# A change to a kernel

A Trainium2 kernel in Tile. Each change is traced through the code before it is run; then its result is given, and at the end why.

## The inputs

From the reference program:

~~~python
D_MODEL = 1024
BATCH = 1
SEQ = 256
DEPTH = 2
GRID_W = 64
CTX_LEN = 256
N_EVEN = (DEPTH + 1) // 2
N_ODD = DEPTH // 2
EPS = 1e-6
ROPE_BASE = 10000.0
CHUNK = 128
Q_BLOCK = 128
RET_HEADS = 8
RET_DK = 64
RET_DV = 64
RET_WIDTH = RET_HEADS * RET_DV
SSD_HEADS = 8
SSD_HEADDIM = 64
SSD_INNER = SSD_HEADS * SSD_HEADDIM
SSD_GROUPS = 2
SSD_STATE = 128
SSD_CONV = 5
CONV_CH = SSD_INNER + 2 * SSD_GROUPS * SSD_STATE
IN0_SPLITS = [RET_WIDTH, 2 * RET_WIDTH, 3 * RET_WIDTH, 4 * RET_WIDTH, 4 * RET_WIDTH + SSD_INNER, 4 * RET_WIDTH + SSD_INNER + CONV_CH]
IN0_WIDTH = 4 * RET_WIDTH + SSD_INNER + CONV_CH + 2 * SSD_HEADS
MIX0_WIDTH = RET_WIDTH + SSD_INNER
MLA_HEADS = 16
QK_NOPE = 64
QK_ROPE = 32
V_HEAD = 64
KV_RANK = 256
Q_RANK = 768
IN1_WIDTH = Q_RANK + KV_RANK + QK_ROPE
MLA_WIDTH = MLA_HEADS * V_HEAD
_FF_CEIL = -(-8 * D_MODEL // 3)
D_FF = -(-_FF_CEIL // 256) * 256
kernel_name = 'hybrid_retention_ssd_mla_prefix_dit'
~~~

The reference program's inputs, by name, type and shape:

~~~text
x: float32 [1, 256, 1024]
c: float32 [1, 1024]
ctx: float32 [1, 256, 1024]
c_ctx: float32 [1024]
w_ada: float32 [2, 1024, 6144]
b_ada: float32 [2, 6144]
w_ffn_gate: float32 [2, 1024, 2816]
w_ffn_up: float32 [2, 1024, 2816]
w_ffn_down: float32 [2, 2816, 1024]
ret_ssd_w_in: float32 [1, 1024, 3600]
ssd_conv_w: float32 [1, 5, 1024]
ssd_conv_b: float32 [1, 1024]
ssd_dt_bias: float32 [1, 2, 8]
ssd_a_log: float32 [1, 2, 8]
ssd_d: float32 [1, 8]
ssd_norm_w: float32 [1, 512]
ret_decay_logit: float32 [1, 2, 8]
ret_gn_w: float32 [1, 512]
ret_ssd_w_out: float32 [1, 1024, 1024]
mla_w_in: float32 [1, 1024, 1056]
mla_q_norm_w: float32 [1, 768]
mla_w_uq: float32 [1, 768, 1536]
mla_kv_norm_w: float32 [1, 256]
mla_w_ukv: float32 [1, 256, 2048]
mla_w_out: float32 [1, 1024, 1024]
final_norm_w: float32 [1024]
~~~

## The kernel

This version passes the check below. Parts that the changes do not touch are left out, as marked.

~~~python
from contextlib import ExitStack
from collections import deque
import numpy as np
import concourse.bass as bass
import concourse.tile as tile
from concourse import mybir
from concourse._compat import with_exitstack
F32 = mybir.dt.float32
F32R = mybir.dt.float32r
I32 = mybir.dt.int32
AF = mybir.ActivationFunctionType
ALU = mybir.AluOpType
AX = mybir.AxisListType
PSUM = bass.MemoryType.PSUM
EPS = 1e-6
NHEAP = 75
LA = 4
LD = 2
PVD = 2
F1 = 3
NSL = 2
# ... lines 22 to 47 stand in the diff
CPM, CPR, CEB, CLO = 0, 128, 256, 258
NCST = 386
MAGIC = 0x5F3759DF
class Feed:
    def __init__(self, nc, rawp, tile):
        self.nc, self.rawp, self.tile = nc, rawp, tile
        self.loads, self.units = [], []
        self.raw, self.parts = {}, {}
        self.nl = self.ns = self.nu = 0
        self.last = {}
    def add(self, ap, parts):
        li, c = len(self.loads), 0
        self.loads.append((ap, sum(parts)))
        for n in parts:
            self.last[li] = len(self.units)
            self.units.append((li, c, n))
            c += n
    def load_to(self, li):
        while self.nl <= min(li, len(self.loads) - 1):
            ap, n = self.loads[self.nl]
            t = self.rawp.tile([128, 2112], F32, tag="raw", name="raw")
            self.nc.sync.dma_start(out=t[:, 0:n], in_=ap)
            self.raw[self.nl] = t
            self.nl += 1
    def split_to(self, u, eng=None):
        while self.ns <= min(u, len(self.units) - 1):
            li, c0, n = self.units[self.ns]
            self.load_to(li + LD - 1)
            src = self.raw[li][:, c0:c0 + n]
            hi, lo = self.tile("wh", F32R), self.tile("wl", F32R)
            self.nc.scalar.copy(hi[:, 0:n], src)
            (eng or self.nc.vector).tensor_tensor(lo[:, 0:n], src, hi[:, 0:n].bitcast(F32), op=ALU.subtract)
            self.parts[self.ns] = (hi, lo)
            if self.last[li] == self.ns:
                del self.raw[li]
                self.load_to(li + LD)
            self.ns += 1
# ... lines 85 to 90 left out
def hybrid_kernel(ctx, tc, xin, prm_in, cst_in, ph_in, wad0, wad, wv, win0, win, wo0, wgu, wdn, wi1, wkv, wuq, wo1, out, dbg=None):
    nc = tc.nc
    PE, DVE, ACT, POOL = nc.tensor, nc.vector, nc.scalar, nc.gpsimd
    dbg = dbg or {}
    CSE, GSE, MSE, AFE = DVE, DVE, POOL, DVE
    cpool = ctx.enter_context(tc.tile_pool(name="cpool", bufs=1))
    small = ctx.enter_context(tc.tile_pool(name="small", bufs=24))
    rawp = ctx.enter_context(tc.tile_pool(name="rawp", bufs=NRAW))
    heap = ctx.enter_context(tc.tile_pool(name="heap", bufs=NHEAP))
    dram = ctx.enter_context(tc.tile_pool(name="dram", bufs=1, space=bass.MemoryType.DRAM))
    psp = ctx.enter_context(tc.tile_pool(name="psp", bufs=8, space=PSUM))
    def T(nm, dt=F32):
        return heap.tile([128, 528], dt, tag="t", name=nm)[:, 0:512]
    def B(nm):
        return psp.tile([128, 512], F32, tag="b", name=nm)
    def S(nm, n=96, dt=F32):
        return small.tile([128, 96], dt, tag="s", name=nm)[:, 0:n]
# ... lines 108 to 110 left out
    prm = cpool.tile([128, NPRM], F32, tag="prm", name="prm")
    cst = cpool.tile([128, NCST], F32, tag="cst", name="cst")
    ones = cpool.tile([128, 128], F32, tag="ones", name="ones")
    ident = prm[:, PID:PID + 128]
    feed = Feed(nc, rawp, lambda nm, dt: heap.tile([128, 528], dt, tag="t", name=nm))
# ... lines 116 to 147 left out
        PE.matmul(ps, wh, xh, start=first, stop=False)
        PE.matmul(ps, wh, xl, start=False, stop=False)
        PE.matmul(ps, wl, xh, start=False, stop=last)
    def gemm(x, nk, cols=(0, 512), mid=None):
        c0, c1 = cols
        ps = B("g")
# ... lines 154 to 179 left out
    def rsqrt(x, n):
        i = S("ri", n, I32)
        DVE.tensor_scalar(out=i, in0=x.bitcast(I32), scalar1=1, scalar2=None, op0=ALU.logical_shift_right)
        r = S("rj", n, I32)
        DVE.tensor_scalar(out=r, in0=i, scalar1=-1, scalar2=MAGIC, op0=ALU.mult, op1=ALU.add)
        r = r.bitcast(F32)
        for a, b, c in ((0.5, None, -1.5), (0.375 ** 0.5, -1.25 / 0.375 ** 0.5, 1.875)):
            t, r2 = S("rt", n), S("rr", n)
            DVE.scalar_tensor_tensor(out=t, in0=r, scalar=a if b else -a, in1=r, op0=ALU.mult, op1=ALU.mult)
            DVE.tensor_tensor(t, t, x, op=ALU.mult)
            if b:
                DVE.scalar_tensor_tensor(out=t, in0=t, scalar=b, in1=t, op0=ALU.add, op1=ALU.mult)
            DVE.scalar_tensor_tensor(out=r2, in0=t, scalar=abs(c), in1=r, op0=ALU.add, op1=ALU.mult)
            r = r2
        return r
    def softplus(x, n):
        na, e, d, s, z, t, m = (S("sp%d" % i, n) for i in range(7))
        DVE.scalar_tensor_tensor(out=na, in0=x, scalar=-1.0, in1=x, op0=ALU.mult, op1=ALU.min)
        ACT.activation(e, na, AF.Exp)
        DVE.tensor_scalar(out=d, in0=e, scalar1=2.0, scalar2=None, op0=ALU.add)
        DVE.reciprocal(d, d)
        DVE.tensor_tensor(s, e, d, op=ALU.mult)
        DVE.tensor_tensor(z, s, s, op=ALU.mult)
        DVE.tensor_scalar(out=t, in0=z, scalar1=1.0 / 15, scalar2=None, op0=ALU.mult)
        for c in (13, 11, 9, 7, 5, 3):
            DVE.scalar_tensor_tensor(out=t, in0=t, scalar=1.0 / c, in1=z, op0=ALU.add, op1=ALU.mult)
        DVE.scalar_tensor_tensor(out=t, in0=t, scalar=1.0, in1=s, op0=ALU.add, op1=ALU.mult)
        DVE.tensor_scalar(out=m, in0=x, scalar1=0.0, scalar2=None, op0=ALU.max)
        r = S("spr", n)
        DVE.scalar_tensor_tensor(out=r, in0=t, scalar=2.0, in1=m, op0=ALU.mult, op1=ALU.add)
        return r
    def bcast_rows(r, nch):
        ps = B("rb")
        for c in range(nch):
            PE.matmul(ps[:, c * 128:(c + 1) * 128], r[:, c:c + 1].to_broadcast([128, 128]), ident, start=True, stop=True)
        return ps
    def rstd_r(sumsqs, chunks, n, mid=None):
        ps = B("st")
        nch = len(chunks)
        ms = None
        for i, q in enumerate(sumsqs):
            o = i * nch
            if i and mid:
                mid()
            for j, c in enumerate(chunks):
                PE.matmul(ps[:, o + j:o + j + 1], q[:, c * 128:(c + 1) * 128], ones[:, 0:1], start=True, stop=True)
            m = S("ms", nch)
            if ms is None:
                DVE.tensor_scalar(out=m, in0=ps[:, o:o + nch], scalar1=1.0 / n, scalar2=EPS, op0=ALU.mult, op1=ALU.add)
            else:
                DVE.scalar_tensor_tensor(out=m, in0=ps[:, o:o + nch], scalar=1.0 / n, in1=ms, op0=ALU.mult, op1=ALU.add)
            ms = m
        return rsqrt(ms, nch)
    def rstd(sumsqs, chunks, n):
        return bcast_rows(rstd_r(sumsqs, chunks, n), len(chunks))
    class SumSq:
        def __init__(self, cols):
            self.cols, self.acc = cols, []
        def add(self, x, last=False):
            c0, c1 = self.cols
            q = T("sq")
            ACT.activation(q[:, c0:c1], x[:, c0:c1], AF.Square)
            if last or not self.acc:
                self.acc.append(q)
            else:
                POOL.tensor_tensor(self.acc[0][:, c0:c1], self.acc[0][:, c0:c1], q[:, c0:c1], op=ALU.add)
    mod = [cpool.tile([128, 48, 2], F32, tag="mod%d" % l, name="mod%d" % l) for l in range(2)]
    badj = cpool.tile([128, 2, 48], F32, tag="badj", name="badj")
    csil = cpool.tile([128, 8, 32], F32, tag="csil", name="csil")
    piece_in, piece_ps = {}, {}
    def piece_load(k):
        piece_in[k] = [T("pc") for _ in range(4)]
        for g in range(4):
            nc.sync.dma_start(out=piece_in[k][g], in_=wad0[k, g])
    def piece_mm(k):
        t = piece_in.pop(k)
        ps = piece_ps[k] = B("ad")
        for i in range(2):
            for g in range(4):
                PE.matmul(ps[32 * g:32 * g + 32, 0:256], csil[:, 2 * g + i, :], t[g][:, i * 256:i * 256 + 256], start=(i == 0), stop=(i == 1), tile_position=(0, 32 * g))
    def piece_sel(k):
        ev = T("adev")
        ACT.copy(ev[:, 0:256], piece_ps.pop(k)[:, 0:256])
        p2 = B("ad2")
        for b in range(2):
            PE.matmul(p2[:, 2 * b:2 * b + 2], ev[:, b * 128:(b + 1) * 128], prm[:, PS2:PS2 + 2], start=True, stop=True)
# ... lines 266 to 274 stand in the diff
            if i >= 40:
                return
            if hold:
                t = [T("ar") for _ in range(4)]
                for q in range(4):
                    nc.sync.dma_start(out=t[q], in_=wad[i // 4, i % 4][:, q * 512:(q + 1) * 512])
                t = [t[q // 2][:, q % 2 * 256:q % 2 * 256 + 256] for q in range(8)]
            else:
                r = rawp.tile([128, 2112], F32, tag="raw", name="ar")
                nc.sync.dma_start(out=r[:, 0:2048], in_=wad[i // 4, i % 4])
                t = [r[:, q * 256:(q + 1) * 256] for q in range(8)]
# ... lines 286 to 292 stand in the diff
                ada_load()
            t = ada_raw.popleft()
            for n in range(2):
                for g in range(4):
# ... lines 297 to 326 stand in the diff
            u, a, hi, lo = T("nu"), T("na"), T("xh", F32R), T("xl", F32R)
            DVE.tensor_tensor(u[:, c0:c1], h[k][:, c0:c1], rb[:, 0:c1 - c0], op=ALU.mult)
            for p, q, r in parts:
                sc, sh = mod[l][:, scale * 8 + k, r:r + 1], mod[l][:, shift * 8 + k, r:r + 1]
                ACT.activation(hi[:, p:q], u[:, p:q], AF.Identity, bias=sh, scale=sc)
                DVE.tensor_scalar(out=a[:, p:q], in0=u[:, p:q], scalar1=sc, scalar2=sh, op0=ALU.mult, op1=ALU.add)
            DVE.tensor_tensor(lo[:, c0:c1], a[:, c0:c1], hi[:, c0:c1].bitcast(F32), op=ALU.subtract)
            x.append((hi, lo))
        return on_k
    BOTH = [(0, 256, 1), (256, 512, 0)]
    LATP = [(256, 512, 0)]
    nc.sync.dma_start(out=prm, in_=prm_in)
    h = []
    for k in range(8):
        t = T("h")
        nc.sync.dma_start(out=t, in_=xin[k])
        h.append(t)
    piece_load(0)
    feed.load_to(0)
    piece_load(1)
    ada_ahead[0] = 12
    DVE.memset(ones, 1.0)
    DVE.memset(csil, 0.0)
    cc = prm[:, PC:PC + 16]
    th = S("th", 16)
    ACT.activation(th, cc, AF.Tanh, scale=0.5)
    DVE.tensor_scalar(out=th, in0=th, scalar1=0.5, scalar2=0.5, op0=ALU.mult, op1=ALU.add)
    DVE.tensor_tensor(csil[:, :, 0:2], th.rearrange("p (k r) -> p k r", r=2), cc.rearrange("p (k r) -> p k r", r=2), op=ALU.mult)
# ... lines 355 to 395 stand in the diff
        for p, q, r in BOTH:
            sc, sh = mod[0][:, 8 + k, r:r + 1], mod[0][:, k, r:r + 1]
            ACT.activation(hi[:, p:q], h[k][:, p:q], AF.Identity, bias=sh, scale=sc)
# ... lines 399 to 425 stand in the diff
    nc.sync.dma_start(out=cst, in_=cst_in)
    h = rs = None
    xr = []
    for n in range(6):
        t = T("xr")
        ACT.copy(t, gps[n])
        xr.append(t)
    gps = None
    la_r = cpool.tile([128, 16], F32, tag="lar", name="la_r")
    nd = S("nd", 16)
    DVE.tensor_scalar(out=nd, in0=prm[:, PDL:PDL + 16], scalar1=-1.0, scalar2=None, op0=ALU.mult)
    spd = softplus(nd, 16)
    DVE.tensor_scalar(out=la_r, in0=spd, scalar1=-1.0, scalar2=None, op0=ALU.mult)
    na = cpool.tile([128, 16], F32, tag="na", name="na")
    ACT.activation(na, prm[:, PAL:PAL + 16], AF.Exp)
    DVE.tensor_scalar(out=na, in0=na, scalar1=-1.0, scalar2=None, op0=ALU.mult)
    def silu(u, eng):
        t = T("th")
        ACT.activation(t, u, AF.Tanh)
        if eng is DVE:
# ... lines 446 to 450 left out
    DVE.tensor_scalar(out=chalf, in0=prm[:, PCW:PCW + 48], scalar1=0.5, scalar2=None, op0=ALU.mult)
    def conv(m, src, eng=None):
        eng = eng or DVE
        acc = T("cv")
        w = lambda d: chalf[:, 5 * m + d:5 * m + d + 1]
        ACT.activation(acc, src, AF.Identity, bias=chalf[:, 40 + m:41 + m], scale=w(2))
        a3 = acc.rearrange("p (s t) -> p s t", s=2)
# ... lines 458 to 506 left out
    DVE.tensor_tensor(la, dt, na.unsqueeze(1).to_broadcast([128, 4, 16]), op=ALU.mult)
# ... lines 508 to 533 left out
        DVE.tensor_scalar(out=cx[0:8, 128:256], in0=cumr[0:8, 384:512], scalar1=cumr[0:8, 383:384], scalar2=None, op0=ALU.add)
        DVE.tensor_scalar(out=cx[32:40, 256:384], in0=cumr[32:40, 256:384], scalar1=cumr[32:40, 384:385], scalar2=None, op0=ALU.add)
# ... lines 536 to 539 left out
        DVE.tensor_tensor(wj, tot, cum, op=ALU.subtract)
        ACT.activation(wj, wj, AF.Exp)
        DVE.tensor_tensor(wj, wj, dt, op=ALU.mult)
# ... lines 543 to 555 left out
    ps = None
# ... lines 557 to 573 left out
    xm = [None] * 8
# ... lines 575 to 579 left out
        for parts in (((0, 0, 512),), ((1, 0, 512),), ((2, 256, 512), (3, 256, 512))):
# ... lines 581 to 619 left out
        DVE.tensor_tensor(blk(a0, 0), blk(sc[0], 0), blk(M, 0), op=ALU.mult)
        DVE.tensor_tensor(blk(M, 1), blk(sc[1], 1), blk(M, 1), op=ALU.mult)
        m2 = M.rearrange("p (c i) -> p c i", c=4)[:, 2:4]
        DVE.tensor_tensor(m2, sc[2].rearrange("p (c i) -> p c i", c=4)[:, 0:4:3], m2, op=ALU.mult)
        DVE.scalar_tensor_tensor(out=blk(a0, 1), in0=blk(sc[0], 1), scalar=w(0, 0), in1=blk(u[0], 1), op0=ALU.mult, op1=ALU.mult)
        DVE.scalar_tensor_tensor(out=blk(u[1], 0), in0=blk(sc[1], 0), scalar=w(1, 1), in1=blk(u[1], 0), op0=ALU.mult, op1=ALU.mult)
        DVE.scalar_tensor_tensor(out=blk(u[0], 3), in0=blk(sc[2], 1), scalar=w(0, 2), in1=blk(u[0], 3), op0=ALU.mult, op1=ALU.mult)
        DVE.scalar_tensor_tensor(out=blk(u[1], 2), in0=blk(sc[2], 2), scalar=w(1, 3), in1=blk(u[1], 2), op0=ALU.mult, op1=ALU.mult)
# ... lines 628 to 673 left out
    raw = {}
    def rope(ps, scale):
        t = T("qk")
        ACT.activation(t, ps, AF.Copy, scale=scale)
        return t
    def rope2(t):
        tl = t[:, 256:512]
        ps = B("pm")
        PE.matmul(ps[:, 0:256], cst[:, CPR:CPR + 128], tl, start=True, stop=True)
        r = T("rt")
        DVE.tensor_tensor(r[:, 0:256], ps[:, 0:256], rop[:, 256:512], op=ALU.mult)
        POOL.tensor_tensor(tl, tl, rop[:, 0:256], op=ALU.mult)
        DVE.tensor_tensor(tl, tl, r[:, 0:256], op=ALU.add)
    H2 = (slice(0, 64), slice(64, 128))
    def lay(p):
        t = raw.pop(("k", p))
        ks = [T("ks", F32R) for _ in range(2)]
        for n in range(2):
            a, b = H2[n], H2[1 - n]
            ACT.copy(ks[n][a, :], t[a, :])
            DVE.tensor_tensor(ks[n][b, :], t[a, :], ks[n][a, :].bitcast(F32), op=ALU.subtract)
        t = raw.pop(("q", p))
        qd = [T("qd", F32R) for _ in range(2)]
        ql = T("ql", F32R)
        for n in range(2):
            a, b = H2[n], H2[1 - n]
            ACT.copy(qd[n][a, :], t[a, :])
            ACT.copy(qd[n][b, :], t[a, :])
            DVE.tensor_tensor(ql[a, :], t[a, :], qd[n][a, :].bitcast(F32), op=ALU.subtract)
        return ks, qd, ql
    def ret_masks(hd):
        f, b = T("mf"), T("mb")
        ACT.activation(f, efc, AF.Exp, scale=la_r[:, hd:hd + 1])
        ACT.activation(b, ebc, AF.Exp, scale=la_r[:, 8 + hd:9 + hd])
        POOL.affine_select(out=f[:, 0:128], in_=f[:, 0:128], compare_op=ALU.is_ge, fill=0.0, base=0, pattern=[[1, 128]], channel_multiplier=-1)
        POOL.affine_select(out=b[:, 128:256], in_=b[:, 128:256], compare_op=ALU.is_gt, fill=0.0, base=0, pattern=[[-1, 128]], channel_multiplier=1)
        f2 = f.rearrange("p (a b i) -> p a b i", a=2, b=2)
        b2 = b.rearrange("p (a b i) -> p a b i", a=2, b=2)
        POOL.tensor_tensor(f2[:, :, 0, :], f2[:, :, 0, :], b2[:, :, 1, :], op=ALU.add)
        POOL.tensor_tensor(f[:, 384:512], f[:, 384:512], b[:, 0:128], op=ALU.add)
        POOL.tensor_tensor(b[:, 256:384], b[:, 256:384], f[:, 128:256], op=ALU.add)
        POOL.tensor_copy(b2[:, :, 1, :], f2[:, :, 0, :])
        return f, b
# ... lines 717 to 730 stand in the diff
                w = 512 - i0
                am = []
                for n in range(2):
                    ps = B("rs")
                    s = slice(j * 128, (j + 1) * 128)
                    PE.matmul(ps[:, 0:w], ks[n][:, s], qd[n][:, i0:512], start=True, stop=False)
                    PE.matmul(ps[:, 0:w], ks[n][H2[n], s], ql[H2[n], i0:512], start=False, stop=True)
                    f, b = mk[n]
                    a = T("ra")
                    DVE.tensor_tensor(a[:, 0:w], ps[:, 0:w], (f, b, f, b)[j][:, 0:w], op=ALU.mult)
                    am.append(a)
                return am
            am = scores(0)
            yield from slack(RZ)
            for j in range(4):
# ... lines 746 to 748 left out
                for n in range(2):
                    hd = 2 * p + n
                    PE.matmul(yps[H2[n], i0:512], vc[j][:, hd * 64:hd * 64 + 64], am[n][:, 0:w], start=(j == 0), stop=(j == 3), tile_position=(0, 64 * n))
                am = am2
                yield
            y, q = T("yr"), T("yq")
# ... lines 755 to 761 stand in the diff
            ms = S("ms", 8)
            DVE.tensor_scalar(out=ms, in0=ps[:, 0:8], scalar1=1.0 / 64, scalar2=EPS, op0=ALU.mult, op1=ALU.add)
            r = rsqrt(ms, 8)
            re = T("re")
            DVE.tensor_copy(re.rearrange("p (n d) -> p n d", n=8), r.unsqueeze(2).to_broadcast([128, 8, 64]))
            q = ps = None
            yield from slack(RN)
            rb = B("rb")
            for c in range(4):
                PE.matmul(rb[:, c * 128:(c + 1) * 128], re[:, c * 128:(c + 1) * 128], ident, start=True, stop=True)
            DVE.scalar_tensor_tensor(out=y, in0=y, scalar=prm[:, PGN + p:PGN + p + 1], in1=rb, op0=ALU.mult, op1=ALU.mult)
            yret[p] = y
            y = re = rb = None
            yield
    def fill(n):
        while n > 0 and side:
            lane = side.popleft()
            try:
                next(lane)
                n -= 1
                side.append(lane)
            except StopIteration:
                pass
# ... lines 785 to 806 stand in the diff
    sss = SumSq((0, 512))
    def ssd_fin():
        while len(zs) < 4:
            yield
        for m in range(4):
            DVE.tensor_tensor(yssd[m], yssd[m], zs[m], op=ALU.mult)
            sss.add(yssd[m], last=(m == 3))
            if m % 2:
                yield
        yield from slack(SN)
        r = rstd_r(sss.acc, [0, 1, 2, 3], 512)
        yield from slack(RN)
        rs = bcast_rows(r, 4)
# ... lines 820 to 826 stand in the diff
        ACT.activation(t, ps, AF.Copy, scale=0.5)
        silu(t, GSE)
        return t
    def opener():
# ... lines 831 to 838 stand in the diff
    for p in range(4):
        for key, scale in (("q", 1.0), ("k", 0.125)):
            t = rope(gemm(x0, 8, mid=midA), scale)
            todo.append((key, p, t))
    def gated():
        for p in list(zg):
            if p in yret:
                y = yret.pop(p)
                DVE.tensor_tensor(y, y, zg.pop(p), op=ALU.mult)
                xm[4 + p] = split(y, "m")
    for m in range(8):
        t = gate()
        if m < 4:
            zs.append(t)
# ... lines 853 to 857 left out
    for k in range(8):
        t = T("h")
        nc.sync.dma_start(out=t, in_=xin[k])
        h.append(t)
    t = None
    def residual(k, ps, l, gate, parts):
        for a, b, r in parts:
            DVE.scalar_tensor_tensor(out=h[k][:, a:b], in0=ps[:, a:b], scalar=mod[l][:, gate * 8 + k, r:r + 1], in1=h[k][:, a:b], op0=ALU.mult, op1=ALU.add)
    def project(x, l, gate, parts, tick=lambda k: None, NG=4, on_k=None):
        cols = (parts[0][0], parts[-1][1])
        ss = SumSq(cols)
        k = 0
        pss = gemm_group(x, NG, cols, on_k=on_k)
        for k in range(8):
            ps = pss[k] if k < NG else gemm(x, 8, cols)
            residual(k, ps, l, gate, parts)
# ... lines 874 to 894 stand in the diff
            pre = None
            for m in range(11):
                if half == 0 and m < 2:
                    if m == 0:
                        pre = gemm_group(x, 4, cols, on_k=on_k)
                    pg, pu = pre[2 * m], pre[2 * m + 1]
                else:
                    pre = None
                    pg = gemm(x, 8, cols)
                    pu = gemm(x, 8, cols)
                sg = T("sg")
                ACT.activation(sg[:, c0:c1], pg[:, c0:c1], AF.Silu)
                DVE.tensor_tensor(sg[:, c0:c1], sg[:, c0:c1], pu[:, c0:c1], op=ALU.mult)
                hid.append(split(sg, "hd", cols))
                if half or m != 1:
                    mid(m)
            if half == 1:
                x = None
            for k in range(8):
                ps = gemm(hid, 11, cols)
                residual(k, ps, l, 5, parts)
                if half == 1:
                    so.add(h[k], last=(k == 7))
                if half == 1:
                    tick(k)
            hid = None
        return so
    def tail(k):
        if k < TK:
            fill(TF)
            gated()
        while xm[k] is None:
            fill(1)
# ... lines 928 to 959 stand in the diff
        ACT.copy(t, pss[m])
        q = T("sq")
        ACT.activation(q, pss[m], AF.Square)
        ckv.append((t, q))
    kpe = T("kpe")
    ACT.copy(kpe, pss[2])
    def rope_mla(t, o):
        ps = B("pm")
        tl = t[:, o:o + 256]
        PE.matmul(ps[:, 0:256], cst[:, CPM:CPM + 128], tl, start=True, stop=True)
        r = T("rr")
        DVE.tensor_tensor(r[:, 0:256], ps[:, 0:256], mS, op=ALU.mult)
        DVE.tensor_tensor(tl, tl, mC, op=ALU.mult)
# ... lines 973 to 977 left out
    for m in range(6):
        ps = pss[3 + m] if m < 4 else gemm(x1, 8, LAT)
        t = T("cq")
        ACT.copy(t[:, 256:512], ps[:, 256:512])
        ssq.add(ps, last=(m == 5))
        cq.append(t)
        if m == 3:
# ... lines 985 to 997 stand in the diff
    xq, xo = [], []
# ... lines 999 to 1005 stand in the diff
            hi, lo, s = kH[2 * p + n], kL[2 * p + n], ps[H2[n], :]
            ACT.copy(hi[0:64, :], s)
            DVE.tensor_tensor(lo[0:64, :], s, hi[0:64, :].bitcast(F32), op=ALU.subtract)
            dmar(hi[64:96, :], kpeh[0:32, :])
            dmar(lo[64:96, :], kpel[0:32, :])
    def place_q(p, ps):
        qH[p], qL[p] = T("qH", F32R), T("qL", F32R)
        ready[p] = clock[0] + QS
        for n in range(2):
            o = slice(256 * n, 256 * n + 256)
            s = ps[H2[n], 256:512]
            ACT.copy(qH[p][0:64, o], s)
# ... lines 1018 to 1022 left out
    def quarter(u, slot):
        w = [feed.get(0) for _ in range(2)]
        for m in range(2):
            ps = B("k")
# ... lines 1027 to 1034 left out
        for cc in range(2):
            ps = B("va")
# ... lines 1037 to 1048 left out
        mid = lambda k: slot() if k % 3 == 1 else None
        if not xq:
            rb = bcast_rows(rq, 2)
# ... lines 1052 to 1054 left out
        ps = gemm(xq, 6, LAT, mid=mid)
# ... lines 1056 to 1064 left out
        ps = B("as")
# ... lines 1066 to 1068 left out
        DVE.reduce_max(mx, ps, axis=AX.X)
        DVE.tensor_scalar(out=mx, in0=mx, scalar1=-SC, scalar2=None, op0=ALU.mult)
        t = T("P")
        ACT.activation(t, ps, AF.Exp, bias=mx, scale=SC, accum_out=sm)
        DVE.reciprocal(sm, sm)
        POOL.tensor_scalar(out=t, in0=t, scalar1=sm, scalar2=None, op0=ALU.mult)
        return t
    def turn(P, pt, qt):
        ps = B("tp")
        for c in range(4):
            PE.transpose(ps[:, c * 128:(c + 1) * 128], P[:, c * 128:(c + 1) * 128], ident)
        o = pt.rearrange("p (c q) -> p c q", c=4)[:, :, qt * 128:(qt + 1) * 128]
        (ACT.copy if qt == 0 else DVE.tensor_copy)(o, ps.rearrange("p (c q) -> p c q", c=4))
    def attend(p, pt):
        ps = B("ya")
        for c in range(4):
            for n in range(2):
                hd = 2 * p + n
                PE.matmul(ps[H2[n], 0:256], va[hd // 4][c // 2][:, c % 2 * 256 + hd % 4 * 64:c % 2 * 256 + hd % 4 * 64 + 64], pt[:, n * 1024 + c * 256:n * 1024 + c * 256 + 256],
                          start=(c == 0), stop=(c == 3), tile_position=(0, 64 * n))
        hi, lo = T("oh", F32R), T("ol", F32R)
        ACT.copy(hi[:, 256:512], ps[:, 0:256])
        DVE.tensor_tensor(lo[:, 256:512], ps[:, 0:256], hi[:, 256:512].bitcast(F32), op=ALU.subtract)
        xo.append((hi, lo))
    def attention():
        Ps, pts = {}, {}
        for hd in range(16 + DA):
            if hd < 16:
                while ready.get(hd // 2, 1 << 30) > clock[0]:
                    yield
                for qt in range(2):
                    Ps[hd, qt] = score(hd, qt)
                    yield
            e = hd - DA
            if e >= 0:
                n = e % 2
                if n == 0:
                    pts[e // 2] = rawp.tile([128, 2112], F32, tag="raw", name="pt")
                for qt in range(2):
                    turn(Ps.pop((e, qt)), pts[e // 2][:, n * 1024:(n + 1) * 1024], qt)
                    yield
                if n == 1:
                    attend(e // 2, pts.pop(e // 2))
                    yield
    rq = rstd_r(ssq.acc, [2, 3], 768)
# ... lines 1114 to 1126 stand in the diff
    ada_until(9)
    def tail1(k):
        clock[0] += QS
        for _ in range(3):
            next(att, None)
        while len(xo) <= k:
            next(att)
    ada_load(4, hold=True)
    ss = project(xo, 1, 2, LATP, NG=4, on_k=tail1, tick=lambda k: feed.split_to(feed.nu + LA + k - 4))
    dump("h3", h[1][:, 256:512])
    hw = []
    def weigh(k):
# ... lines 1139 to 1145 stand in the diff
    ACT.copy(rbs[:, 0:256], rb[:, 0:256])
    for k in range(8):
        o = T("o")
        if k in PF:
            POOL.tensor_tensor(o[:, 0:256], hw[k], rbs[:, 0:256], op=ALU.mult)
        else:
            DVE.tensor_tensor(o[:, 0:256], hw[k], rb[:, 0:256], op=ALU.mult)
        (nc.sync if k % 2 == 0 else nc.scalar).dma_start(out=out[k], in_=o[:, 0:256])
def _consts():
# ... lines 1155 to 1164 left out
    for g in range(4):
        for r in range(2):
            pc[32 * g + r, PS8 - PID + 2 * g + r] = 1.0
# ... lines 1168 to 1192 left out
def _layout(inp):
# ... lines 1194 to 1201 left out
    a["prm"] = np.concatenate([
# ... lines 1203 to 1205 left out
        rows(g["ssd_dt_bias"][0]), rows(g["ssd_a_log"][0]), rows(g["ret_decay_logit"][0]),
        cols(g["mla_q_norm_w"][0]), cols(g["mla_kv_norm_w"][0]), cols(g["final_norm_w"]), pc], 1)
    wa = g["w_ada"]
# ... lines 1209 to 1215 stand in the diff
        return t.reshape(m // n_per, n_per, 128, nk * 128).transpose(0, 2, 1, 3).reshape(m // n_per, 128, n_per * nk * 128)
    def grouped(t, n, per):
        q = t.reshape(t.shape[0], 128, per, 512).transpose(0, 2, 1, 3).reshape(-1, 128, 512)
# ... lines 1219 to 1223 left out
    pairs = [w[:, b + 128 * m:b + 128 * (m + 1)] for m in range(4) for b in (0, 512)]
    wi = tiles(np.concatenate([w[:, 2560:3584]] + pairs + [w[:, 2048:2560], w[:, 1536:2048]], 1), 8, 1)
# ... lines 1226 to 1230 left out
    for i in range(2):
        ga, up = tiles(g["w_ffn_gate"][i], 8, 1), tiles(g["w_ffn_up"][i], 8, 1)
        gu.append(grouped(np.concatenate([ga, up], -1), 4, 4))
        d = g["w_ffn_down"][i]
        dn.append(np.concatenate([tiles(d[:1408], 11, 1), tiles(d[1408:], 11, 1)], 0))
# ... lines 1236 to 1246 left out
_ORDER = ["xin", "prm", "cst", "ph", "wad0", "wad", "wv", "win0", "win", "wo0", "wgu", "wdn", "wi1", "wkv", "wuq", "wo1"]
def kernel(**inputs):
# ... lines 1249 to 1253 left out
    for name in _ORDER:
        a = np.ascontiguousarray(laid[name])
        arrays[f"in_{name}_dram"] = a
        args.append(nc.dram_tensor(f"in_{name}_dram", a.shape, mybir.dt.from_np(a.dtype), kind="ExternalInput").ap())
# ... lines 1258 to 1263 left out
~~~

## The check

Each version is built for the chip and then run in the instruction-level simulator with its race detector on. The run must end, and the outputs must be finite and agree with the reference within bounds. A version can fail by a data race, a semaphore race, a deadlock, NaN or inf, wrong values, a read of memory that it has not written, or a refusal by the build. The simulator fills memory that was never written with NaN and refuses most reads of bytes that still belong to an earlier tile. Tile gives a tile its slot at its first write; tiles of one tag take their slots in the order in which the code first writes them, while other ready work may be reordered; a deadlock over slots is found when the kernel is built.

## Change 1, to the kernel above

~~~diff
--- before.py
+++ after.py
@@ -22,26 +22,35 @@
 DA = 2
 FA = (1, 4, 7)
 RK = 7
+G0 = (1, 2, 1)
+G1 = (1, 2, 1)
+G2 = (1, 2, 1)
+RD = 1
+DQ = 'sync'
 RS = 2
-ADA = (2, 6)
+ADA = (2, 5)
 ADB = ()
 FB = (0, 1, 2, 3, 4, 5, 6, 7)
 F2 = 4
 MS = {mybir.EngineType.PE}
 MD = {mybir.EngineType.PE, mybir.EngineType.DVE}
-QS = 4
+QS = 5
+MA = {mybir.EngineType.PE, mybir.EngineType.DVE, mybir.EngineType.Activation}
+SQP = ()
+GM = 3
 RY = 2
 RZ = 1
 RQ = 1
-PF = (1, 4, 7)
+PF = ()
 CT = (0,)
-RN = 2
+RN = 4
 SN = 0
 TK = 4
 TF = 3
 NRAW = 4
 CTX = (0, 256)
 LAT = (256, 512)
+ADA_CHUNKS = [(0, 2), (0, 3), (0, 4), (0, 5), (1, 0), (1, 1), (1, 3), (1, 4), (1, 2), (1, 5)]
 PC, PBA, PCW, PCB, PGN, PSN, PD, PDT, PAL, PDL, PQN, PKN, PFN = 0, 16, 112, 152, 160, 164, 168, 172, 188, 204, 220, 226, 228
 PID, PS2, PS8 = 236, 364, 366
 NPRM = 374
@@ -266,9 +275,8 @@
         m = mod[0][:, 0:16, :].rearrange("p (s k) r -> p s k r", s=2)[:, :, k, :]
         bb = badj[:, 0, 0:16].rearrange("p (s k) -> p s k", s=2)[:, :, k:k + 1]
         DVE.tensor_tensor(m, p2[:, 0:4].rearrange("p (s r) -> p s r", s=2), bb.to_broadcast([128, 2, 2]), op=ALU.add)
-    ada_src = [(0, 2), (0, 3), (0, 4), (0, 5), (1, 0), (1, 1), (1, 2), (1, 3), (1, 4), (1, 5)]
     ada_raw = deque()
-    ada_next, ada_done, ada_ahead = [0], [0], [0]
+    ada_next, ada_cnt, ada_ahead, ada_ev = [0], [0], [0], []
     def ada_load(n=1, hold=False):
         for _ in range(n):
             i = ada_next[0]
@@ -286,7 +294,6 @@
             ada_raw.append(t)
             ada_next[0] += 1
     def ada_gen(i):
-        l, c = ada_src[i]
         ps = B("ad")
         for j in range(4):
             if not ada_raw:
@@ -297,30 +304,37 @@
                     PE.matmul(ps[32 * g:32 * g + 32, 0:256], csil[:, 2 * j + n, :], t[4 * n + g], start=(j + n == 0), stop=(j + n == 4), tile_position=(0, 32 * g))
             if ada_next[0] < ada_ahead[0]:
                 ada_load()
+            if j == 2:
+                ada_flush()
             yield
         ev = T("adev")
         ACT.copy(ev[:, 0:256], ps[:, 0:256])
+        ada_ev.append((i, ev))
         yield
-        p2 = B("ad2")
-        for b in range(2):
-            PE.matmul(p2[:, 8 * b:8 * b + 8], ev[:, b * 128:(b + 1) * 128], prm[:, PS8:PS8 + 8], start=True, stop=True)
-        o = c * 8
-        DVE.tensor_tensor(
-            mod[l][:, o:o + 8, :].rearrange("p (g b) r -> p b g r", g=4),
-            p2[:, 0:16].rearrange("p (b g r) -> p b g r", b=2, g=4),
-            badj[:, l, o:o + 8].rearrange("p (g b) -> p b g", g=4).unsqueeze(3).to_broadcast([128, 2, 4, 2]), op=ALU.add)
-        ada_done[0] = i + 1
-        yield
+    def ada_flush():
+        while ada_ev:
+            i, ev = ada_ev.pop()
+            l, c = ADA_CHUNKS[i]
+            p2 = B("ad2")
+            for b in range(2):
+                PE.matmul(p2[:, 8 * b:8 * b + 8], ev[:, b * 128:(b + 1) * 128], prm[:, PS8:PS8 + 8], start=True, stop=True)
+            o = c * 8
+            DVE.tensor_tensor(
+                mod[l][:, o:o + 8, :].rearrange("p (g b) r -> p b g r", g=4),
+                p2[:, 0:16].rearrange("p (b g r) -> p b g r", b=2, g=4),
+                badj[:, l, o:o + 8].rearrange("p (g b) -> p b g", g=4).unsqueeze(3).to_broadcast([128, 2, 4, 2]), op=ALU.add)
     def ada_all():
         for i in range(10):
             yield from ada_gen(i)
     ada_it = ada_all()
-    def ada_step(n=1):
+    def ada_step(n=1, upto=10):
         for _ in range(n):
-            next(ada_it, None)
+            if ada_cnt[0] < 5 * upto:
+                ada_cnt[0] += 1
+                next(ada_it)
     def ada_until(i):
-        while ada_done[0] < i:
-            ada_step()
+        ada_step(max(0, 5 * i - ada_cnt[0]))
+        ada_flush()
     def modulate(h, rb, l, shift, scale, parts, x):
         c0, c1 = parts[0][0], parts[-1][1]
         def on_k(k):
@@ -355,41 +369,6 @@
     DVE.tensor_copy(badj, prm[:, PBA:PBA + 96].rearrange("p (l c) -> p l c", l=2))
     for o in (8, 32):
         DVE.tensor_scalar(out=badj[:, :, o:o + 8], in0=badj[:, :, o:o + 8], scalar1=1.0, scalar2=None, op0=ALU.add)
-    with tc.manual_schedule(engines=MS):
-        sps = [B("st") for _ in range(4)]
-        acc = [None, None]
-        NS = 2
-        for k in range(8):
-            q = T("sq")
-            e = k % 2
-            if e == 0:
-                ACT.activation(q, h[k], AF.Square)
-            else:
-                DVE.tensor_tensor(q, h[k], h[k], op=ALU.mult)
-            if k >= NS:
-                if acc[e] is None:
-                    acc[e] = q
-                else:
-                    (POOL, DVE)[e].tensor_tensor(acc[e], acc[e], q, op=ALU.add)
-            if k < NS or k >= 6:
-                q = q if k < NS else acc[e]
-                for c in range(4):
-                    PE.matmul(sps[c][:, 0:1], q[:, c * 128:(c + 1) * 128], ones[:, 0:1], start=(k == 0), stop=(k == 7))
-        ms = S("ms", 4)
-        for c in range(4):
-            DVE.tensor_scalar(out=ms[:, c:c + 1], in0=sps[c][:, 0:1], scalar1=1.0 / 1024, scalar2=EPS, op0=ALU.mult, op1=ALU.add)
-        sps = q = acc = None
-        piece_mm(0)
-        r = rsqrt(ms, 4)
-        feed.split_to(1, POOL)
-        rb = bcast_rows(r, 4)
-        piece_sel(0)
-        rs = T("rs")
-        ACT.copy(rs, rb)
-        DVE.tensor_tensor(h[0], h[0], rb, op=ALU.mult)
-        rb = None
-        for k in range(1, 8):
-            POOL.tensor_tensor(h[k], h[k], rs, op=ALU.mult)
     x0 = []
     def on_k(k):
         a, hi, lo = T("na"), T("xh", F32R), T("xl", F32R)
@@ -399,27 +378,50 @@
             DVE.tensor_scalar(out=a[:, p:q], in0=h[k][:, p:q], scalar1=sc, scalar2=sh, op0=ALU.mult, op1=ALU.add)
         DVE.tensor_tensor(lo, a, hi.bitcast(F32), op=ALU.subtract)
         x0.append((hi, lo))
+    with tc.manual_schedule(engines=MA):
+        acc = None
+        for k in range(8):
+            q = T("sq")
+            ACT.activation(q, h[k], AF.Square)
+            if acc is not None:
+                (POOL if k in SQP else DVE).tensor_tensor(q, acc, q, op=ALU.add)
+            acc = q
+        ps = B("st")
+        for c in range(4):
+            PE.matmul(ps[:, c:c + 1], acc[:, c * 128:(c + 1) * 128], ones[:, 0:1], start=True, stop=True)
+        ms = S("ms", 4)
+        DVE.tensor_scalar(out=ms, in0=ps[:, 0:4], scalar1=1.0 / 1024, scalar2=EPS, op0=ALU.mult, op1=ALU.add)
+        ps = q = acc = None
+        piece_mm(0)
+        r = rsqrt(ms, 4)
+        rb = bcast_rows(r, 4)
+        DVE.tensor_tensor(h[0], h[0], rb, op=ALU.mult)
+        piece_sel(0)
+        feed.split_to(1, POOL)
+        piece_mm(1)
+        on_k(0)
+        piece_sel(1)
+        rs = T("rs")
+        ACT.copy(rs, rb)
+        rb = None
+        for k in range(1, 8):
+            POOL.tensor_tensor(h[k], h[k], rs, op=ALU.mult)
     gps = [B("g") for _ in range(6)]
-    def group_mm(k):
+    def group_mm(k, mid):
         xh, xl = x0[k]
         w = [feed.get(2) for _ in range(2)]
         for n, ps in enumerate(gps):
             wh, wl = w[n // 3]
             sl = slice((n % 3) * 128, (n % 3 + 1) * 128)
+            if n == GM:
+                mid()
             mm3(ps, wh[:, sl], wl[:, sl], xh, xl, k == 0, k == 7)
-    on_k(0)
     piece_load(2)
+    on_k(1)
     for k in range(8):
         if k + 3 < 8:
             piece_load(k + 3)
-        if 0 < k < 6:
-            piece_mm(k + 2)
-        group_mm(k)
-        if k == 0:
-            piece_mm(1)
-            piece_sel(1)
-            on_k(1)
-            piece_mm(2)
+        group_mm(k, lambda: piece_mm(k + 2) if k < 6 else None)
         if k < 6:
             piece_sel(k + 2)
             on_k(k + 2)
@@ -717,14 +719,20 @@
     def slack(n):
         for _ in range(n):
             yield
-    def ret_gen(pairs):
-        for p in pairs:
-            mk = [ret_masks(2 * p), ret_masks(2 * p + 1)]
+    rlay = {}
+    def ret_prep(p):
+        rlay[p] = [ret_masks(2 * p), ret_masks(2 * p + 1)]
+        yield
+        while ("k", p) not in raw:
             yield
-            while ("k", p) not in raw:
-                yield
-            ks, qd, ql = lay(p)
-            yield from slack(RY)
+        rlay[p] = rlay[p], lay(p)
+        yield
+    def ret_gen(p, nxt=None):
+        if True:
+            if p not in rlay:
+                yield from ret_prep(p)
+                yield from slack(RY)
+            mk, (ks, qd, ql) = rlay.pop(p)
             yps = B("yr")
             def scores(j):
                 i0 = 0 if j < 2 else 256
@@ -755,7 +763,11 @@
             ACT.copy(y, yps)
             ACT.activation(q, yps, AF.Square)
             ks = qd = ql = mk = yps = am = am2 = f = b = None
-            yield from slack(RQ)
+            if nxt:
+                yield
+                yield from ret_prep(nxt)
+            else:
+                yield from slack(RQ)
             ps = B("gn")
             for c in range(4):
                 PE.matmul(ps[:, 2 * c:2 * c + 2], q[:, c * 128:(c + 1) * 128], cst[:, CEB:CEB + 2], start=True, stop=True)
@@ -785,22 +797,22 @@
     def lane(*gens):
         for g in gens:
             yield from g
-    todo, zs = [], []
+    todo, zs = deque(), []
     def roped():
-        key, p, t = todo.pop()
+        key, p, t = todo.popleft()
         rope2(t)
         raw[key, p] = t
     def midA(k):
         if k in FA:
             fill(1)
-        if k == RK and todo:
+        if k == RK and len(todo) >= RD:
             roped()
         if k in ADA:
             ada_step()
     def midB(k):
         if k in FB:
             fill(1)
-        if k == RK and todo:
+        if k in (RK - 4, RK) and todo:
             roped()
         if k in ADB:
             ada_step()
@@ -820,7 +832,7 @@
         for p in range(4):
             DVE.scalar_tensor_tensor(out=yssd[p], in0=yssd[p], scalar=prm[:, PSN + p:PSN + p + 1], in1=rs, op0=ALU.mult, op1=ALU.mult)
             xm[p] = split(yssd[p], "m")
-        yield
+            yield
     def gate():
         ps = gemm(x0, 8, mid=midB)
         t = T("zg")
@@ -831,8 +843,9 @@
         ssd_decays()
         yield
         yield from ssd_gen()
-        side.append(lane(ret_gen((1,)), ssd_fin(), ret_gen((3,))))
-        yield from ret_gen((0, 2))
+        side.append(lane(ret_gen(1, 3), ssd_fin(), ret_gen(3)))
+        yield from ret_gen(0, 2)
+        yield from ret_gen(2)
     side = deque([opener()])
     rop, efc, ebc = T("rop"), T("ef"), T("eb")
     nc.sync.dma_start(out=rop, in_=ph_in[1])
@@ -874,21 +887,21 @@
             ss.add(h[k], last=(k == 7))
             tick(k)
         return ss
-    def normed(ss, chunks, l, shift, scale, parts, x):
+    def normed(ss, chunks, l, shift, scale, parts, x, fill=(1, 2, 1)):
         with tc.manual_schedule(engines=MD):
-            r = rstd_r(ss.acc, chunks, 1024, mid=ada_step)
-            ada_step(2)
+            r = rstd_r(ss.acc, chunks, 1024, mid=lambda: ada_step(fill[0]))
+            ada_step(fill[1])
             rb = bcast_rows(r, len(chunks))
             f = modulate(h, rb, l, shift, scale, parts, x)
             f(0)
-            ada_step()
+            ada_step(fill[2])
         return lambda k: f(k) if k else None
-    def ffn(l, ss, parts, mid=lambda m: None, tick=lambda k: None):
+    def ffn(l, ss, parts, gap, mid=lambda m: None, tick=lambda k: None):
         cols = (parts[0][0], parts[-1][1])
         c0, c1 = cols
         chunks = list(range(c0 // 128, c1 // 128))
         x = []
-        on_k = normed(ss, chunks, l, 3, 4, parts, x)
+        on_k = normed(ss, chunks, l, 3, 4, parts, x, gap)
         so = SumSq(cols)
         for half in range(2):
             hid = []
@@ -928,32 +941,29 @@
             gated()
         if k == 6:
             ada_until(1)
-    def hold(k):
-        if k < 4:
+    def hold(k, n=4):
+        if k < n:
             ada_load(hold=True)
-        else:
+        if k > 3:
             feed.split_to(feed.nu + LA + k - 4)
-    ss = project(xm, 0, 2, BOTH, tick=hold, on_k=tail)
+    ss = project(xm, 0, 2, BOTH, tick=lambda k: hold(k, sum(G0)), on_k=tail)
     dump("h1", h[1])
     ada_until(3)
     def mid0(m):
         if m == 2:
-            ada_ahead[0] = 24
+            ada_ahead[0] = 32
             ada_load()
-        if ada_done[0] < 6:
-            ada_step()
-    ss = ffn(0, ss, BOTH, mid=mid0, tick=hold)
+        ada_step(upto=8)
+    ss = ffn(0, ss, BOTH, G0, mid=mid0, tick=hold)
     dump("h2", h[1])
-    ada_until(6)
+    ada_until(8)
     x1 = []
-    on_k = normed(ss, [0, 1, 2, 3], 1, 0, 1, BOTH, x1)
-    ada_ahead[0] = 36
-    ada_load(2)
+    on_k = normed(ss, [0, 1, 2, 3], 1, 0, 1, BOTH, x1, G1)
     mla = T("mla")
     nc.sync.dma_start(out=mla, in_=ph_in[4])
     mC, mS = mla[:, 0:256], mla[:, 256:512]
     pss = gemm_group(x1, 7, cols=[(0, 512)] * 3 + [LAT] * 4, on_k=on_k)
-    ada_step(2)
+    ada_step(1, 9)
     ckv = []
     for m in range(2):
         t = T("ckv")
@@ -985,13 +995,12 @@
             pss = None
             rk = rstd_r([q for _, q in ckv], [0, 1, 2, 3], 256)
         if m == 4:
-            ada_step()
             rb = bcast_rows(rk, 4)
             for n, (t, _) in enumerate(ckv):
                 DVE.scalar_tensor_tensor(out=t, in0=t, scalar=prm[:, PKN + n:PKN + n + 1], in1=rb, op0=ALU.mult, op1=ALU.mult)
                 xkv.append(split(t, "kv"))
             rb = ckv = None
-    ada_step()
+    ada_until(9)
     x1 = None
     SC = float(96.0 ** -0.5)
     R96 = slice(0, 96)
@@ -999,7 +1008,7 @@
     kH, kL, qH, qL, va = {}, {}, {}, {}, {}
     kpeh, kpel = split(kpe, "kpe")
     def dmar(o, i):
-        nc.sync.dma_start(out=o.bitcast(F32), in_=i.bitcast(F32))
+        getattr(nc, DQ).dma_start(out=o.bitcast(F32), in_=i.bitcast(F32))
     def place_k(p, ps):
         for n in range(2):
             kH[2 * p + n], kL[2 * p + n] = T("kH", F32R), T("kL", F32R)
@@ -1114,13 +1123,12 @@
     att = attention()
     def slot0():
         clock[0] += 1
-        ada_step()
+        ada_step(upto=9)
     def slot1():
         clock[0] += 1
         for _ in range(NSL):
             next(att, None)
-        if ada_done[0] < 9:
-            ada_step()
+        ada_step(upto=9)
     quarter(0, slot0)
     for u in range(1, 4):
         quarter(u, slot1)
@@ -1139,7 +1147,7 @@
         t = T("hw")[:, 0:256]
         DVE.tensor_scalar(out=t, in0=h[k][:, 256:512], scalar1=prm[:, PFN + k:PFN + k + 1], scalar2=None, op0=ALU.mult)
         hw.append(t)
-    ss = ffn(1, ss, LATP, mid=lambda m: ada_step(), tick=weigh)
+    ss = ffn(1, ss, LATP, G2, mid=lambda m: ada_until(10) if m > 3 else ada_step(), tick=weigh)
     dump("h4", h[1][:, 256:512])
     rb = rstd(ss.acc, [2, 3], 1024)
     rbs = T("rbs")
@@ -1209,7 +1217,7 @@
     w0 = wa[0][:, 0:2048].reshape(4, 2, 128, 2, 8, 128)
     a["wad0"] = w0.transpose(4, 0, 2, 1, 3, 5).reshape(8, 4, 128, 512)
     a["wad"] = np.stack([wa[l][:, c * 1024:(c + 1) * 1024].reshape(4, 2, 128, 1024).transpose(0, 2, 1, 3).reshape(4, 128, 2048)
-                         for l in range(2) for c in range(6) if l or c > 1])
+                         for l, c in ADA_CHUNKS])
     def tiles(w, nk, n_per):
         m = w.shape[1] // 128
         t = w.reshape(nk, 128, m, 128).transpose(2, 1, 0, 3).reshape(m, 128, nk * 128)
~~~

### Trace

1. Hunks in order.
   - Constants: `ADA`, `QS=5`, `RN=4`, `PF=()`, `MA`, `GM`, `RD`, `G0..G2`, and the list `ADA_CHUNKS`.
   - The ada generator: five yields per chunk, a separate `ada_flush`, the counter `ada_cnt`. Touches tags "b", "t", "raw" and `mod`.
   - Head: one statistics bank, a longer manual block, and `piece_mm` inside `group_mm`.
   - Retention: `ret_prep` and `rlay` prefetch masks and `lay` tiles; the `todo` queue becomes FIFO.
   - `ssd_fin`: the yield moves into the loop.
   - `normed`, `ffn`, `hold`, `mid0`: new step counts, `ada_ahead` 32.
   - MLA and attention: fewer ada steps, `DQ='sync'`.
   - `_layout`: `wad` follows `ADA_CHUNKS`.

2. Does the generator end early? `ada_gen` yields four times in the `j` loop and once after `ada_ev.append((i, ev))`, so five per chunk and 50 in all. `ada_step` guards `next(ada_it)`, now without a default, by `ada_cnt[0] < 5 * upto` with `upto` at most 10. The 50th call meets the 50th yield. No StopIteration.

3. Does the DRAM order match? `for l, c in ADA_CHUNKS` stacks ten chunks, and `l, c = ADA_CHUNKS[i]` names the destination. Chunk 6 is (1,3), chunk 8 is (1,2), on both sides. `wad[i // 4, i % 4]` still covers 40 loads. Matches.

4. Is each `mod` chunk written before its reader in program order? Taking `midA` to run once for each of the eight `k` (the body of `gemm` is left out), eight gemms with `ADA=(2, 5)` give 16 steps.
   - Step 8 (chunk 1, j=2) flushes chunk 0; step 13 flushes chunk 1. Step 15 leaves chunk 2 in `ada_ev`, and step 16 starts chunk 3 and loads index 12 through `if not ada_raw`.
   - The `ada_step()` of the convolution loop adds two to these 16, so step 18 (chunk 3, j=2) flushes chunk 2, and `ada_until(1)` in `tail(6)` steps `max(0, 5-18)=0` times and finds nothing to flush. The gate (0,2) was already written. A lower count would be made up by the same call.
   - `ada_until(3)` gives at least 15 steps, so (0,3) and (0,4) exist before `ffn(0)`.

5. Layer 0 feed-forward. `hold` put loads 15 to 18 in heap tiles. `ss.acc` has two entries, so `mid` runs once and `G0` makes steps 19 to 22, consuming 15, making the copy to `ev`, then consuming 16 and 17. Load 18 remains for m=0 (step 23). At m=2 `ada_ahead` is 32 and load 19 is issued. Half 0 reaches step 32; step 23 flushes chunk 3, that is (0,5), before `residual(k, ps, l, 5, parts)`. Half 1 reaches step 40 and `upto=8` stops it. Loads 0 to 31 are then consumed exactly.

6. The extra `ada_load()` at m=2 of half 1: does it overfill "raw"? Two ada tiles are then outstanding, and the feed holds two (`load_to(li + LD - 1)`, then `load_to(li + LD)` after the `del`). That is 4 of `NRAW=4`; each later load follows the readers of the tile it replaces. The loads stop at index 31 by `ada_next[0] < ada_ahead[0]`. No cycle.

7. Layer 1. `ada_until(8)` flushes chunk 7, so (1,0), (1,1), (1,3), (1,4) are present. `G1` makes steps 41 to 44 from held loads 32 to 35; `ada_step(1, 9)` is step 45; `ada_until(9)` flushes (1,2) before `project(xo, 1, 2, ...)`. The slots with `upto=9` do nothing. `ada_load(4, hold=True)` brings 36 to 39; `G2` makes 46 to 49; m=0 makes step 50; m=4 calls `ada_until(10)`, which flushes (1,5) before the first gate-5 residual.

8. PSUM around `gemm_group(x1, 7, ...)`. Seven outputs, `rb` and the open "ad" bank seem to make nine of eight. The earlier code also stood after exactly four matmul steps of a chunk here: 36 steps of six per chunk, then 4, with the copy in the following `ada_step(2)`. So the occupancy is that of the passing version; how `gemm_group` fits it is left out. The change adds no bank there.

9. Head. Squares are chained by `tensor_tensor(q, acc, q)` over eight tiles, and `acc` holds the full sum. Four matmuls write `ps[:, c:c + 1]` of one bank, each `start=True, stop=True`. The Trainium skill's PSUM page says that such a start clears bits and not data, over the bank; no group stays open, so columns 0 to 2 survive. `ms` reads `ps[:, 0:4]`, all four written.

10. Does `on_k(0)` read before its writers? `DVE.tensor_tensor(h[0], ...)` and `piece_sel(0)` precede it in code; `piece_sel(1)` and the POOL product into `h[1]` precede `on_k(1)`. `x0` is filled 0, 1, then `k + 2`, so `x0[k]` exists at each `group_mm(k)`. With PE, DVE and ACT in program order, every producer stands before its consumer, so the manual block has no backward wait for data.

11. Head banks and pieces. At k=0, n=3 the lambda runs `piece_mm(2)`, loaded by `piece_load(2)`. At k=3 it runs `piece_mm(5)`, loaded at k=2; at k=5, `piece_mm(7)`, loaded at k=4; at k=6 and 7 it returns None. Banks: six `gps`, one "ad", one "ad2", eight in all. `rb` has its last reader, `ACT.copy(rs, rb)`, before the first `gps` write. A piece matmul between two accumulations goes to its own bank, so it clears no bits of the `gps` groups. Fits exactly.

12. Retention. Can `lay` pop a missing `("q", p)`? `todo.popleft()` ropes q0, k0, q1, k1 in order, so k present implies q present. The last element, k3, is roped in the first gate at k=3, since `midB` now tests `(RK - 4, RK)`. `ret_prep(3)` therefore cannot wait forever. After it `rlay[3]` is a pair, and `mk, (ks, qd, ql) = rlay.pop(p)` unpacks it. Within one lane `ret_prep` finishes before the next `ret_gen`, so a half-made entry is never seen.

13. Heap. `rlay[3]` keeps 4 mask and 5 `lay` tiles across `ssd_fin`, replacing two raw tiles: about 7 more. A late-gate estimate: `x0` 16, feed about 10, `xm` 8, values 4, rope and decay tiles 3, `yret` and `zg` 6, the active lane 13, `rlay[3]` 9, making 69 of 75. Hidden lines prevent an exact total; no overflow shows, but the margin is thin.

14. `ssd_fin` keeps its `rs` bank over three yields. Worst case beside the grouped projection: four outputs, open "ad", `rs`, one `yps`, and one score bank at a time, eight. The reads are all DVE and depend on nothing later, so the bank is freed.

15. Attention and output. With `QS=5`, `tail1` adds 5 to the clock before `while len(xo) <= k`, so the last `ready` is reached and no endless yield follows. `PF=()` puts all final products on DVE with `rb` from PSUM and `hw` from SBUF, one PSUM input, legal. `rbs` is written and unread, harmless. `DQ='sync'` leaves the queue as it was.

16. Weighing. No certain fault was found. The riskiest new access is the read of a modulation chunk whose write now waits for a flush, and `ada_until`, ending in `ada_flush()`, closes it at the checked points, with step 23 closing (0,5). The residual risk is a slot deadlock from the prefetched tiles of step 13. The forecast is a pass.

Verdict before the run: it passes the check (chance of passing: 81 in 100).

### Result

The version passed the check.

## Why change 1 passed

A near version read memory that it had not written, or went out of bounds:

~~~text
RuntimeError: Attempt to read data for sbuf tensor mod1_76 (id: 10) accessed memory that's uninitialized
~~~

From that version to this one (the hunks that bear on the fault; 20 others are left out):

~~~diff
--- before.py
+++ after.py
@@ -307,5 +315,5 @@
         while ada_ev:
             i, ev = ada_ev.pop()
-            l, c = ada_src[i]
+            l, c = ADA_CHUNKS[i]
             p2 = B("ad2")
             for b in range(2):
@@ -1144,5 +1148,5 @@
         DVE.tensor_scalar(out=t, in0=h[k][:, 256:512], scalar1=prm[:, PFN + k:PFN + k + 1], scalar2=None, op0=ALU.mult)
         hw.append(t)
-    ss = ffn(1, ss, LATP, mid=lambda m: ada_step(), tick=weigh)
+    ss = ffn(1, ss, LATP, G2, mid=lambda m: ada_until(10) if m > 3 else ada_step(), tick=weigh)
     dump("h4", h[1][:, 256:512])
     rb = rstd(ss.acc, [2, 3], 1024)
~~~

The easiest place to break is the last modulation chunk. `ada_gen` now ends after `ada_ev.append((i, ev))`; the write into `mod[l]` happens only in `ada_flush`, reached at `j == 2` of a following chunk or through `ada_until`. Chunk index 9, (1, 5), has no following chunk. In the second feed-forward, `G2` makes steps 46 to 49 and `m` = 0 makes step 50, which leaves its `ev` queued. At `m` = 4 `ada_until(10)` adds no step but flushes, before the first gate-5 `residual` reads `mod[1]`.

The near version had the same queue and flush, but `mid=lambda m: ada_step()`. Once its 50 steps were spent, each call did nothing, and no flush followed the queuing of the last `ev`. Columns 40 to 47 of `mod[1]` were never written. Its message names `mod1_76` and uninitialized data. The reader is likely `residual`, since the message names no instruction; the other five layer-1 chunks had been flushed by `ada_until(9)`.

The rule comes from the code (every queued `ev` needs a later flush before its reader) and from the checker's message. The other layer-1 chunks are held by `ada_until(8)` and `ada_until(9)`, the layer-0 chunks by the flushes at steps 8, 13, 18 and 23.

On a chip. No chip run of this version is shown, and a pass in the simulator leaves that open.

The trace in hindsight. The forecast was right. Step 7 decided it: it counts to step 50 and names `ada_until(10)` as the flush of (1, 5) before the gate-5 residual. Step 16 then named the delayed flush as the riskiest read, though it quoted (0, 5) rather than (1, 5).

Step 4 assumed the body of `gemm`, step 8 rested on the omitted `gemm_group`, and steps 13 and 14 on estimates of live tiles and banks. The result settles that this build found no slot deadlock; it does not confirm 69 heap tiles or eight banks as exact counts.

To carry over. When a generator's last action is deferred into a queue that its next item drains, check who drains the final item, and that this stands before its first reader.
